# A change to a kernel

A Trainium2 kernel in raw Bass. Each change is traced through the code before it is run; then its result is given, and at the end why.

## The inputs

From the reference program:

~~~python
D_MODEL = 1024
BATCH = 1
SEQ = 256
DEPTH = 2
CHUNK = 64
N_MIXERS = 2
N_A_LAYERS = (DEPTH + 1) // 2
N_B_LAYERS = DEPTH // 2
EPS = 1e-6
RET_HEADS = 4
RET_QK_DIM = D_MODEL // RET_HEADS
RET_V_DIM = 2 * RET_QK_DIM
RET_V_WIDTH = RET_HEADS * RET_V_DIM
RET_IN_WIDTH = 2 * D_MODEL + 2 * RET_V_WIDTH
ROPE_BASE = 10000.0
SGU_BLOCK = 128
SGU_GROUPS = 8
SGU_FFN = 6 * D_MODEL
SGU_HALF = SGU_FFN // 2
SGU_GROUP_DIM = SGU_HALF // SGU_GROUPS
PEER_HEADS = 8
PEER_NKEYS = 128
PEER_EXPERTS = PEER_NKEYS * PEER_NKEYS
PEER_KEY_DIM = 256
PEER_HALF = PEER_KEY_DIM // 2
PEER_TOPK = 16
PEER_TOKEN_BLOCK = 128
DEPTH_2 = 1
MEM_LEN = 256
ATT_WIDTH = D_MODEL // 2
HEAD_DIM = 64
N_ATT_HEADS = ATT_WIDTH // HEAD_DIM
CONV_WIDTH = D_MODEL - ATT_WIDTH
CONV_K = 3
DILATED_PATTERNS = ((128, 1), (512, 4), (2048, 16))
N_MEM_HEADS = 4
MEM_HEAD_DIM = D_MODEL // N_MEM_HEADS
D_FF = 4 * D_MODEL
NORM_EPS = 1e-6
NEG_INF = -1e30
IN_COLS = 3 * ATT_WIDTH + 3 * CONV_WIDTH
def setup_inputs(seed=0):
    out = dict(first_inputs(seed))
    for name, value in second_inputs(seed + 1).items():
        if name != "x":
            out[name + "_2"] = value
    return out
def setup_inputs(seed=0):
    import zlib
    import numpy as np
    out = dict(_drawn_inputs(seed))
    spreads = {}
    factors = {'sgu_b_in': 4.619,
     'sgu_ln_g': 4.043,
     'sgu_ln_b': 7.774,
     'g_mix_2': 3.757,
     'g_attn_out_2': 8.0,
     'g_conv_out_2': 8.0,
     'g_xattn_2': 8.0,
     'g_mem_2': 8.0,
     'g_mlp_2': 4.993,
     'g_final_2': 2.736}
    for name, (base, spread) in spreads.items():
        noise = np.random.default_rng([zlib.crc32(name.encode()), seed]).standard_normal(out[name].shape)
        drawn = base * np.exp(spread * noise) if base else spread * noise
        out[name] = __import__('jax').numpy.asarray(drawn.astype(out[name].dtype))
    for name, factor in factors.items():
        out[name] = (out[name] * factor).astype(out[name].dtype)
    return out
~~~

## The kernel

This version passes the check below. Parts that the changes do not touch are left out, as marked.

~~~python
import collections
from contextlib import ExitStack
import numpy as np
import concourse.bass as bass
from concourse import mybir
F32 = mybir.dt.float32
F32R = mybir.dt.float32r
BF16 = mybir.dt.bfloat16
I32 = mybir.dt.int32
U32 = mybir.dt.uint32
ALU = mybir.AluOpType
ACT = mybir.ActivationFunctionType
AX_X = mybir.AxisListType.X
P = 128
D = 1024
S = 256
TT = S // P
KD = D // P
EPS = 1e-6
CHUNK = 64
RET_HEADS = 4
# ... lines 22 to 32 left out
HEADS = 8
# ... lines 34 to 40 left out
BK = 4
# ... lines 42 to 63 left out
ALL = [(t, g) for t in range(TT) for g in range(2)]
# ... lines 65 to 77 left out
def pick_slots():
    opened = 2 * [{0: (0, 1, 2, 3, 4, 8, 6, 7), OPEN_AT: (5,)}]
    at, before, held = [], [], {}
# ... lines 81 to 92 left out
MODS = [(0, 1), (0, 0), (1, 0), (1, 1), (0, 2), (0, 3), (0, 4), (0, 5), (1, 2), (1, 3), (1, 4), (1, 5)]
# ... lines 94 to 97 left out
def ada_places():
    place, before, held = [], [], {}
# ... lines 100 to 118 left out
    out += [("o_mem", c) for c in range(2)] + [("up", c) for c in range(8)] + [("down", c) for c in range(2)]
    return numbered(out)
def small_in_order():
    def turned(n):
# ... lines 123 to 129 stand in the diff
        out += [("scores", l, c, t) for c in range(4) for t in range(TT)] + mods(7 + 4 * l)
        if l == 1:
            out += turned(6)
        if l == 0:
            out += turned(2) + mods(8, 9)
            out += [("mixed", b) for b in range(CU // 2)] + mods(10)
# ... lines 136 to 143 left out
def two_blocks(nc, w, out):
    MATS = matrices(w)
    blocks, first_block_of = [], {}
# ... lines 147 to 151 left out
        for n, kb in sorted(places, key=lambda place: place[1]) if inner > 1 else places:
            blocks.append(ap[n, kb].rearrange("p (k n) -> p k n", k=BK))
    SUM = sums_in_order()
    SMALL = small_in_order()
# ... lines 156 to 158 left out
    for (name, _, kt, ns) in MATS:
# ... lines 160 to 178 left out
    ADA_AT, ADA_BEFORE = ada_places()
    with ExitStack() as ctx:
        def sb(name, shape, dt=F32):
            return ctx.enter_context(nc.sbuf_tensor(name, shape, dt))
        def sem(name):
            return ctx.enter_context(nc.semaphore(name))
# ... lines 185 to 199 left out
        ones = sb("ones", [P, P])
        junk_base = (nc.sbuf_base + 31) // 32 * 32
        junk = sb("junk", [P, D], BF16)
        ss = sb("ss", [P, TT])
        ms = sb("ms", [P, TT])
        eps = sb("eps", [P, 2])
        root = sb("root", [P, TT])
        rstd = sb("rstd", [P, TT])
        hp = [sb("head_even", [P, 8]), sb("head_odd", [P, 8])]
# ... lines 209 to 220 stand in the diff
        r_qT, r_kT = at("r_qT", 4096, KD, S), at("r_kT", 6144, KD, S)
        r_ygT = (at("r_yg_high", 4096, 16, S, dt=F32R), at("r_yg_low", 8192, 16, S, dt=F32R))
        r_v, r_h, r_g = at("r_v", 8192, TT, 2048), at("r_h", 4096, TT, D), at("r_g", 12288, TT, 2048)
        r_sT, r_decay = at("r_sT", 16384, RET_HEADS, 384), at("r_decay", 17920, RET_HEADS, 384)
# ... lines 225 to 227 left out
        early_raw = [at("early_scores", 6144, BK, BN), nc.alloc_sbuf_tensor_at("early_mod", [P, BK, BN], F32, offset=mod_base + 12288)[:]]
# ... lines 229 to 269 left out
        part, ss_last = ms, hp[1][:, 0:TT]
        final_gain, mix_gain, x_gain, f_gain, out_gain = gain[:, 0, :], mod[:, 1, 1, :], gain[:, 1, :], gain[:, 0, :], gain[:, 1, :]
        pair = [ctx.enter_context(nc.psum_tensor(f"pair{i}", [P, 2, 512], F32)) for i in range(3)]
# ... lines 273 to 275 left out
        t_high = sem("t_high")
        w_used = sem("w_used")
        sum_ready = sem("sum_ready")
        sum_taken = [sem(f"sum_taken{i}") for i in range(3)]
        small_ready = sem("small_ready")
        small_taken = [sem(f"small_taken{i}") for i in range(2)]
        x_in, c_in, cst_in, bias_in = sem("x_in"), sem("c_in"), sem("cst_in"), sem("bias_in")
        rope_in, decay_in = sem("rope_in"), sem("decay_in")
        gain_in = [sem("gain_in0"), sem("gain_in1")]
        mix_gain_in, half_ready, x_half = sem("mix_gain_in"), sem("half_ready"), sem("x_half")
        head_ready, head_taken = sem("head_ready"), sem("head_taken")
# ... lines 287 to 293 stand in the diff
        mod_gain_in, mod_gain_used = sem("mod_gain_in"), sem("mod_gain_used")
        kv_ready, kv_taken, mem_gain_in = sem("kv_ready"), sem("kv_taken"), sem("mem_gain_in")
        rope_ang, rope_raw, rope_ready = sem("rope_ang"), sem("rope_raw"), sem("rope_ready")
        scores_ready = sem("scores_ready")
# ... lines 298 to 318 left out
        def own(eng, step):
            count, pending = [0], {}
            def did(ins, signal=step, value=None):
                if signal is step:
                    count[0] += 1
                    value = count[0]
                ins.then_inc(signal, 1)
                pending[signal.name] = (signal, value)
            def settle():
                for signal, value in pending.values():
                    eng.wait_ge(signal, value)
                pending.clear()
            return did, settle
        def wait_block_free(eng, old):
            if old in ends_sum:
                which, value = ends_sum[old]
                eng.wait_ge(kv_ready if which == "kv" else sum_ready, value)
            else:
                eng.wait_ge(w_used, old + 1 - sum(e <= old for e in ends_sum))
# ... lines 338 to 342 left out
        def taken_small(name):
            i = SMALL[name]
            return small_taken[i % 2], i // 2 + 1
        def sum_of(name):
            return pair[SUM[name] % 3]
        def small_of(name):
            return small[SMALL[name] % 2]
# ... lines 350 to 371 left out
        for j in range(len(ADA_AT)):
            ahead = 3 if j < 6 * KD else 2
            start = R - 1 if j < 6 * KD else first_block_of[("sgu_v", 6)] + 3
            loaded_after[max(start, taken_after[j - ahead] + 2 if j >= ahead else 0)].append(j)
        behind_rows = {first_block_of[("sgu_v", 6)] + 2: TT * PICKS, first_block_of[("w_in", 2)] + 2: 2 * TT * PICKS}
        def load_ada(eng, j):
            (l, part), k, old = MODS[2 + j // KD], j % KD, ADA_BEFORE[j]
# ... lines 379 to 385 stand in the diff
                eng.wait_ge(scores_ready, RET_HEADS)
            eng.dma_start(ada_rows[ADA_AT[j]], w["ada_w"][l, k * P:(k + 1) * P, part * D:(part + 1) * D]).then_inc(ada_landed[j][0], 16)
        def mod_of(v):
            l, part = MODS[v]
            return mod[:, part // 3, part % 3, :]
        def norm_count(n, t):
            return TT * NORM[n] + t + 1
        def h_count(n, t, g):
            return 2 * TT * NORM[n] + (2 * g + t if n in BY_HALVES else 2 * t + g) + 1
        def half(g):
            return slice(g * 512, (g + 1) * 512)
        def wait_mod(eng, v):
            for half in range(2):
                eng.wait_ge(*taken_small(("mod", v, half)))
        block = ctx.enter_context(nc.Block())
        bc = lambda ap, shape: ap.broadcast_to(shape)
# ... lines 402 to 409 stand in the diff
            for i in range(limit):
                if raw_before[i] is not None:
                    wait_block_free(sp, raw_before[i])
                if i in early:
                    l = query_first.index(i - 4 - early[i] + R)
                    if early[i] == R:
                        sp.wait_ge(sum_ready, SUM[("sgu_out", 1) if l else ("ret_out", 1)] + 1)
                    else:
                        sp.wait_ge(h_ready, h_count(1 + 2 * l, 1, 1))
# ... lines 419 to 424 stand in the diff
                    load_ada(sp, j)
            for t in range(TT):
                sp.wait_ge(out_ready, t + 1)
                sp.dma_start(out[0, t * P:(t + 1) * P, :], f_out[:, t, :]).then_inc(out_done, 16)
            sp.wait_ge(out_done, 16 * TT)
        @block.gpsimd
        def _(pool):
            def load_gain(dst, row, signal):
                pool.dma_start(dst, bc(row.rearrange("(a d) -> a d", a=1), [P, D])).then_inc(signal, 16)
            def gathers(l):
                for s in range(TT * PICKS):
# ... lines 436 to 439 left out
                    if s == OPEN_AT:
                        pool.wait_ge(small_ready, SMALL[("scores", l, 3, TT - 1)] + 1)
# ... lines 442 to 450 left out
                    if s == 6:
                        pool.wait_ge(sum_ready, SUM[("query", l, 1)] + 1)
# ... lines 453 to 478 left out
            def load_gain_and_bias(v):
                l, part = MODS[v]
# ... lines 481 to 516 left out
        def _(pe):
# ... lines 518 to 521 left out
            def open_small(name):
                i = SMALL[name]
                if i >= 2:
                    pe.wait_ge(small_taken[i % 2], i // 2)
            def split(i):
                pe.wait_ge(w_low, i + 1)
                return ring_high[:, high_at[i]], raw_lows[raw_at[i]]
            def tile_of(lhs, k, t):
                return lhs[:, t, k, :] if len(lhs.shape) == 4 else lhs[:, k, t * P:(t + 1) * P]
            def tile_product(acc, mat, n, step, kb, lhs, t, first, last):
                high, low = split(block_of(mat, n, step))
                for k in range(BK):
                    kk = kb * BK + k
# ... lines 535 to 539 left out
            def rows_product(name, mat, n, lhs, kt, before=None, apart=0):
# ... lines 541 to 545 left out
                for step in range(len(order) - apart):
# ... lines 547 to 550 left out
                    mm.then_inc(sum_ready if step == end else w_used, 1)
                for t in range(TT if apart else 0):
                    for step in range(len(order) - apart, len(order)):
# ... lines 554 to 556 left out
                        if t == TT - 1:
                            mm.then_inc(sum_ready if step == end else w_used, 1)
                    if t == 0:
                        mm.then_inc(half_ready, 1)
            def columns_product(name, mat, n, rhs, kt=KD, before=None, parts=None, during=None, tiles=range(4)):
                parts = range(kt // BK) if parts is None else parts
                if 0 in parts and 0 in tiles:
                    open_sum(name)
                acc = sum_of(name)
                for kb in parts:
# ... lines 567 to 569 left out
                    high, low = split(i)
                    for nt in tiles:
                        if during and kb == parts[0]:
                            during(nt)
                        for k in range(BK):
                            kk = kb * BK + k
                            n_tile = slice(nt * P, (nt + 1) * P)
                            for j, (a, b) in enumerate(((high, rhs[0]), (high, rhs[1]), (low, rhs[0]))):
                                mm = nc.tensor.matmul(acc[:, nt // 2, nt % 2 * S:(nt % 2 + 1) * S], a[:, k, n_tile], b[:, kk, :],
                                                      start=(kk == 0 and nt % 2 == 0 and j == 0), stop=(kk == kt - 1 and j == 2),
# ... lines 580 to 601 stand in the diff
                for half in range(2):
                    name = ("mod", v, half)
                    open_small(name)
# ... lines 605 to 615 stand in the diff
                open_small(name)
                for _ in range(count):
                    nc.tensor.matmul(small_of(name)[:, :].rearrange("p (a b) -> p a b", b=P), ident[:],
                                     ones[:].unsqueeze(1).broadcast_to([P, 4, P]), start=True, stop=True)
            def keep_warm(name, count):
                open_sum(name)
                for _ in range(count):
                    nc.tensor.matmul(sum_of(name)[:, 0, :].rearrange("p (a b) -> p a b", b=P), ident[:],
                                     ones[:].unsqueeze(1).broadcast_to([P, 4, P]), start=True, stop=True)
            def turn_group(n, h, t, g):
# ... lines 626 to 631 left out
                mm.then_inc(small_ready, 1)
            def turn_rows(n, h, tiles=range(TT)):
                if TT - 1 in tiles:
                    keep_running(("hT", n, tiles[0], 0), FILL.get(n, 0))
# ... lines 636 to 638 left out
            def first_tile(n, name, mat, c, step):
                if step == 0:
                    open_sum(name)
                    for g in range(2):
                        pe.wait_ge(*taken_small(("hT", n, 0, g)))
                tile_product(sum_of(name), mat, c, step, step, hT, 0, step == 0, step == 1)
            def second_tile(n, name, mat, c):
                for step in range(2):
                    pe.wait_ge(*taken_small(("hT", n, 1, step)))
                    tile_product(sum_of(name), mat, c, step, step, hT, 1, step == 0, step == 1).then_inc(sum_ready if step else w_used, 1)
# ... lines 649 to 653 left out
            def parts_of_hT(n):
                def wait(kb):
                    for t in range(TT):
                        pe.wait_ge(*taken_small(("hT", n, t, kb)))
                return wait
            def wait_hT(n):
                for t in range(TT):
# ... lines 661 to 668 stand in the diff
                        sum_mod(SUM_BEFORE[c])
                    rows_product(("ret_in", c), ("ret_in",), c, hT, KD)
                for h in range(RET_HEADS):
                    name = ("ret_s", h)
                    pe.wait_ge(*taken_sum(("ret_in", h // 2)))
                    pe.wait_ge(*taken_sum(("ret_in", 2 + h // 2)))
# ... lines 675 to 682 left out
                    mm.then_inc(small_ready, 1)
                for h in range(RET_HEADS):
# ... lines 685 to 688 left out
                    pe.wait_ge(*taken_sum(("ret_in", 4 + h)))
                    open_sum(name)
                    acc = sum_of(name)
# ... lines 692 to 694 left out
                    nc.tensor.matmul(acc[:, 1, :], r_sT[:, h, S:S + P], vh[:, 1, :], start=False, stop=True)\
                        .then_inc(sum_ready, 1)
                    if h == RET_HEADS - 2:
                        keep_running(("ygT", 0), 5)
                def turn_head(h):
                    pe.wait_ge(yg_ready, h + 1)
                    for b in (2 * h, 2 * h + 1):
# ... lines 702 to 706 left out
                        mm.then_inc(small_ready, 1)
                def next_head(kb):
                    if kb + 1 < RET_HEADS:
                        turn_head(kb + 1)
                    for b in (2 * kb, 2 * kb + 1):
                        pe.wait_ge(*taken_small(("ygT", b)))
# ... lines 713 to 715 left out
            def peer(l):
# ... lines 717 to 721 left out
                def head_product(l, head):
# ... lines 723 to 725 left out
                    for kb in range(2):
                        for t in range(TT):
                            pe.wait_ge(*taken_small(("hT", n, t, kb)))
                        high, low = split(first_block_of[mat + (0,)] + kb)
                        for nt in (2 * head, 2 * head + 1):
                            for k in range(BK):
                                kk = kb * BK + k
                                n_tile = slice(nt * P, (nt + 1) * P)
                                for j, (a, b) in enumerate(((high, hT[0]), (high, hT[1]), (low, hT[0]))):
                                    mm = nc.tensor.matmul(sum_of(name)[:, head, nt % 2 * S:(nt % 2 + 1) * S], a[:, k, n_tile], b[:, kk, :],
                                                          start=(kk == 0 and nt % 2 == 0 and j == 0), stop=(kk == KD - 1 and j == 2),
                                                          skip_group_check=True)
# ... lines 738 to 772 left out
                def between(s):
                    if s == 2:
                        scores(1)
                    if s in range(2, 34, 2):
                        c, kb, nt = 2 + (s - 2) // 16, (s - 2) // 8 % 2, (s - 2) // 2 % 4
# ... lines 778 to 799 left out
                for i in range(UNITS):
# ... lines 801 to 804 left out
                    acc = sum_of(name)
# ... lines 806 to 822 left out
            def memory_block(c, kb):
# ... lines 824 to 829 left out
                acc = pair[kv_pair]
                high, low = split(first_block_of[("mem_kv", c)] + kb)
                for k in range(BK):
                    kk = kb * BK + k
                    if c < 2:
                        for nt in range(4):
                            n_tile = slice(nt * P, (nt + 1) * P)
                            for j, (a, b) in enumerate(((high, hT[0]), (high, hT[1]), (low, hT[0]))):
                                mm = nc.tensor.matmul(acc[:, nt // 2, nt % 2 * S:(nt % 2 + 1) * S], a[:, k, n_tile], b[:, kk, :],
                                                      start=(kk == 0 and nt % 2 == 0 and j == 0), stop=(kk == KD - 1 and j == 2),
                                                      skip_group_check=True)
# ... lines 841 to 968 left out
            def memory():
                def scores(h):
                    name = ("matt", h)
                    open_sum(name)
                    acc = sum_of(name)
# ... lines 974 to 977 left out
                    mm.then_inc(sum_ready, 1)
# ... lines 979 to 981 left out
                def attend(h):
                    pe.wait_ge(*taken_small(("mattT", h)))
# ... lines 984 to 990 left out
                    mm.then_inc(small_ready, 1)
                def later_heads(kb):
# ... lines 993 to 998 left out
                    for h in (2, 3):
                        pe.wait_ge(*taken_small(("matto", h)))
# ... lines 1001 to 1012 left out
                for h in range(2):
                    pe.wait_ge(*taken_small(("matto", h)))
# ... lines 1015 to 1020 left out
            def mlp():
                for c in range(8):
                    columns_product(("up", c), ("up",), c, hT, before=parts_of_hT(8), during=None if c else turn_late(8, b_h))
                for c in range(2):
                    rows_product(("down", c), ("down",), c, f_a, 32, lambda kb: pe.wait_ge(a_low, kb + 1), apart=2 * c)
            pe.wait_ge(ones_ready, 2)
            pe.wait_ge(cst_in, 16)
# ... lines 1028 to 1034 stand in the diff
            peer(1)
            hybrid()
            memory()
            mlp()
        @block.vector
        def _(dve):
# ... lines 1041 to 1044 left out
            def lows(upto):
                while split_blocks[0] <= upto:
                    i = split_blocks[0]
                    dve.wait_ge(w_high, i + 1)
                    did(V.tensor_tensor(raw_lows[raw_at[i]], raws[raw_at[i]], ring_high[:, high_at[i]].bitcast(F32), ALU.subtract),
                        w_low, i + 1)
                    split_blocks[0] += 1
            lowered = [0]
            def low_of(dst, high, full, name=None, signal=(dve_step, None)):
                lowered[0] += 1
                dve.wait_ge(t_high, lowered[0])
                did(V.tensor_tensor(dst, full, high.bitcast(F32), ALU.subtract), *(taken_small(name) if name else signal))
# ... lines 1057 to 1062 left out
            def adas(count):
                for j in range(ada_done[0], ada_done[0] + count):
                    v, k = 2 + j // KD, j % KD
                    rows = ada_rows[ADA_AT[j]]
# ... lines 1067 to 1071 left out
                    if k == KD - 1 and v > 2:
                        dve.wait_ge(small_ready, SMALL[("mod", v - 1, 1)] + 1)
# ... lines 1074 to 1081 left out
            def scale_row(v):
                scaled[0] += 1
                dve.wait_ge(mod_gain_in, 16 * scaled[0])
                for half in range(2):
                    name, part = ("mod", v, half), slice(half * 512, (half + 1) * 512)
                    dve.wait_ge(small_ready, SMALL[name] + 1)
# ... lines 1088 to 1115 left out
            def finish_tile(n, t, h, shift):
                if n in (1, 3) and t == 1:
                    lows_hT(n, ((0, 0), (0, 1)))
                dve.wait_ge(root_ready, norm_count(n, t))
# ... lines 1120 to 1124 left out
            def first_half_scaled(h, scale):
                dve.sem_inc(x_half, 1)
                did(V.tensor_tensor(h[:, :, 0:512], x[:, :, 0:512], bc(scale[:, 0:512].unsqueeze(1), [P, TT, 512]), ALU.mult))
            def wait_tile(name, t):
                if t == 0:
                    dve.wait_ge(half_ready, {("ret_out", 1): 1, ("sgu_out", 1): 2, ("down", 1): 3}[name])
                else:
                    dve.wait_ge(sum_ready, SUM[name] + 1)
            def last_product_and_norm(n, name, tmp, gate, h, scale, shift, shift_mod):
                wait_mod(dve, shift_mod)
                for t in range(TT):
# ... lines 1136 to 1142 left out
                    dve.sem_inc(x_ready, 1)
# ... lines 1144 to 1148 left out
            def product_by_halves(n, name, g, scale):
                dve.wait_ge(sum_ready, SUM[name] + 1)
# ... lines 1151 to 1157 left out
                if g:
                    settle()
                    dve.sem_inc(x_ready, TT)
            def add_product(name, c, tmp, gate=None):
                dve.wait_ge(sum_ready, SUM[name] + 1)
                acc = sum_of(name)
# ... lines 1164 to 1166 left out
                else:
                    did(V.tensor_tensor(tmp, acc[:, :, :], bc(gate[:, c * 512:(c + 1) * 512].unsqueeze(1), [P, TT, 512]), ALU.mult),
                        *taken_sum(name))
                    settle()
                    did(V.tensor_tensor(xc, xc, tmp, ALU.add))
                settle()
            def first_modulations():
# ... lines 1174 to 1214 stand in the diff
                did(V.tensor_copy(r_ang, r_pos))
                settle()
                did(V.tensor_scalar(r_ang, r_ang, col[:, 48:49], None, ALU.mult))
                settle()
# ... lines 1219 to 1231 left out
            def rotate(c):
                name = ("ret_in", c)
                dve.wait_ge(sum_ready, SUM[name] + 1)
                acc = sum_of(name)
# ... lines 1236 to 1247 left out
                did(V.tensor_tensor(d[:, :, 0, :], d[:, :, 0, :], ta, ALU.subtract))
                did(V.tensor_tensor(d[:, :, 1, :], d[:, :, 1, :], tb, ALU.add), rope_ready, c + 1)
                settle()
            def retention():
                for c in range(12):
                    if c == 9:
                        scale_row(3)
# ... lines 1255 to 1260 stand in the diff
                for h in range(RET_HEADS):
                    name = ("ret_s", h)
                    dve.wait_ge(small_ready, SMALL[name] + 1)
                    did(V.tensor_tensor(r_sT[:, h, :], small_of(name)[:, 0:384], r_decay[:, h, :], ALU.mult),
                        *taken_small(name))
                    settle()
                    dve.sem_inc(scores_ready, 1)
# ... lines 1268 to 1273 left out
                for h in range(RET_HEADS):
# ... lines 1275 to 1279 left out
                    dve.wait_ge(*taken_sum(("ret_in", 8 + h)))
# ... lines 1281 to 1287 left out
                    dve.sem_inc(yg_ready, 1)
# ... lines 1289 to 1292 left out
                first = first_block_of[("ret_out", 0)]
# ... lines 1294 to 1303 left out
            def choose(l, i, step):
# ... lines 1305 to 1308 left out
                rows = [p_s[:, h // 2, t, h % 2 * 256 + p * P:h % 2 * 256 + (p + 1) * P] for p in range(2)]
                eqs = [p_eq[:, p, :].rearrange("p (a b) -> p a b", b=TOPK) for p in range(2)]
                chose_before()
                if step == 0:
                    dve.wait_ge(*taken_small(("scores", l, h // 2, t)))
# ... lines 1314 to 1420 left out
            def peer(l):
                n = 1 + 2 * l
                lows_hT(n, ((1, 0), (1, 1)))
                first = query_first[l]
# ... lines 1425 to 1522 left out
            def us_low(b):
                high = s_us[0][:, 2 * b:2 * b + 2, :].rearrange("p f (t i) -> p t f i", i=P)
# ... lines 1525 to 1595 left out
            def hybrid():
                def att_max(b):
                    name, stat = ("att", b), b_stat[:, b % 2]
                    dve.wait_ge(sum_ready, SUM[name] + 1)
                    for t in range(TT):
                        part, keys = slice(t * P, t * P + (t + 1) * P), (t + 1) * P
# ... lines 1602 to 1785 left out
        def _(act):
            did, settle = own(act, act_step)
            A = nc.scalar
            split_blocks = [0]
            def highs(upto):
                while split_blocks[0] <= upto:
                    i = split_blocks[0]
                    if high_before[i] is not None:
                        wait_block_free(act, high_before[i])
                    act.wait_ge(w_in[raw_at[i]], 16 * raw_count[i])
                    did(A.activation(ring_high[:, high_at[i]], raws[raw_at[i]], ACT.Copy), w_high, i + 1)
                    split_blocks[0] += 1
            raised = [0]
# ... lines 1799 to 1821 left out
            def last_half_root(n, t):
                one = slice(t, t + 1)
                act.wait_ge(x_ready, norm_count(n, t))
                square(x[:, t, 512:D], ss_last[:, one])
                did(A.activation(root[:, one], ss_last[:, one], ACT.Sqrt, scale=1.0 / D, bias=part[:, one]), root_ready, norm_count(n, t))
            def tile_root(n, t):
                one = slice(t, t + 1)
                root_table()
                act.wait_ge(x_ready, norm_count(n, t))
# ... lines 1831 to 1850 left out
            def take_hT(n, groups=ALL):
                for t, g in groups:
                    name = ("hT", n, t, g)
                    act.wait_ge(small_ready, SMALL[name] + 1)
                    high_of(hT_high[:, 4 * g:4 * g + 4, t * P:(t + 1) * P],
                            small_of(name)[:, :].rearrange("p (k t) -> p k t", t=P))
            def take_small(name, dst, src):
                act.wait_ge(small_ready, SMALL[name] + 1)
                did(A.activation(dst, src, ACT.Copy), *taken_small(name))
            def take_sum(name, dst, func=ACT.Copy):
                act.wait_ge(sum_ready, SUM[name] + 1)
# ... lines 1862 to 1864 left out
            def take_mod(v):
                for half in range(2):
                    name = ("mod", v, half)
                    take_small(name, mod_of(v)[:, half * 512:(half + 1) * 512], small_of(name)[:, :])
            def retention():
                for c in range(4):
                    highs(block_after(("ret_in",), c))
                    if c == 0:
# ... lines 1873 to 1878 stand in the diff
                    if c == 2:
                        act.wait_ge(h_ready, h_count(0, 1, 1))
                        take_mod(2)
                    take_sum(("ret_in", 4 + c), r_v[:, :, c * 512:(c + 1) * 512])
                for c in range(4):
                    highs(block_after(("ret_in",), 8 + c))
# ... lines 1885 to 1887 left out
                def yg_high(h):
                    for b in (2 * h, 2 * h + 1):
                        act.wait_ge(small_ready, SMALL[("ygT", b)] + 1)
                        high_of(r_ygT[0][:, 2 * b:2 * b + 2, :].rearrange("p f t -> p (f t)"), small_of(("ygT", b))[:, :])
                for h in range(RET_HEADS):
                    act.wait_ge(sum_ready, SUM[("ret_y", h)] + 1)
# ... lines 1894 to 1918 left out
            def peer(l):
# ... lines 1920 to 1930 left out
                first = query_first[l]
# ... lines 1932 to 2084 left out
            def memory():
# ... lines 2086 to 2088 left out
                def exponentials(h):
# ... lines 2090 to 2092 left out
                    for t in range(TT):
                        did(A.activation(n_p[:, h % 2, t, :], sum_of(("matt", h))[:, t, 0:S], ACT.Exp, bias=hp[h % 2][:, 2 + t:3 + t],
                                         scale=rstd[:, t:t + 1], accum_out=hp[h % 2][:, 4 + t:5 + t]), e_ready, 2 * (HEADS + h) + t + 1)
                def turned_and_out(h):
                    for g in (h, h + 1):
                        take_small(("mattT", g), n_pT[:, g % 2, :, :].rearrange("p m t -> p (m t)"), small_of(("mattT", g))[:, :])
                    for g in (h, h + 1):
                        act.wait_ge(small_ready, SMALL[("matto", g)] + 1)
# ... lines 2101 to 2114 left out
            def mlp():
                take_hT(8, ((0, 1), (1, 1)))
                for c in range(8):
                    name = ("up", c)
                    highs(block_after(("up",), c))
                    if c == 0:
                        act.wait_ge(x_ready, norm_count(8, 1))
                        for t in range(TT):
                            square(x[:, t, :], ss[:, t:t + 1])
                        act.sem_inc(root_ready, TT)
                    act.wait_ge(sum_ready, SUM[name] + 1)
# ... lines 2126 to 2129 left out
                    act.sem_inc(relu_ready, 1)
# ... lines 2131 to 2146 left out
            act.sem_inc(root_ready, 1)
            act.dma_start(r_pos, bc(w["positions"], [P, S])).then_inc(rope_in, 16)
            act.wait_ge(rstd_ready, 1)
            for t, g in ALL:
                did(A.activation(r_h[:, t, half(g)], x[:, t, half(g)], ACT.Copy, scale=rstd[:, t:t + 1]), h_ready, h_count(0, t, g))
            for t, g in ALL:
                name = ("hT", 0, t, g)
                take_small(name, r_xT[:, 4 * g:4 * g + 4, t * P:(t + 1) * P], small_of(name)[:, :].rearrange("p (k t) -> p k t", t=P))
            highs(0)
# ... lines 2156 to 2165 stand in the diff
            peer(1)
            hybrid()
            memory()
            mlp()
# ... lines 2170 to 2221 left out
~~~

## The check

Each version is built for the chip and then run in the instruction-level simulator with its race detector on. The run must end, and the outputs must be finite and agree with the reference within bounds. A version can fail by a data race, a semaphore race, a deadlock, NaN or inf, wrong values, a read of memory that it has not written, or a refusal by the build. The simulator fills memory that was never written with NaN and refuses most reads of bytes that still belong to an earlier tile. The race detector takes semaphore waits and drains, with what follows from them, as order. Queue order serves between TensorE's matmuls and transposes, except in the row-tile case below; on another engine it does not order a compute instruction's write after an earlier compute instruction's read, whatever the distance. It also counts as data races, when nothing orders them, two engines on one PSUM bank and 32-partition quadrant, reads included; two matmuls from different row tiles of one tiling mode into one bank and quadrant; and two Pool instructions in which different Q7 cores both read or both write the same 16 partitions, the cores being counted from each operand's start partition. A wait on an engine's compute instruction covers its earlier compute instructions. Most reads of SBUF or PSUM bytes last written under another tensor's name are refused, padding included.

## Change 1, to the kernel above

~~~diff
--- before.py
+++ after.py
@@ -123,7 +123,7 @@
         return [("hT", n, t, g) for t, g in (sorted(ALL, key=lambda p: p[1]) if n in BY_HALVES else ALL)]
     def mods(*vs):
         return [("mod", v, half) for v in vs for half in range(2)]
-    out = turned(0) + [("first_mod", v) for v in range(2)] + mods(2, 3, 4) + [("ret_s", h) for h in range(RET_HEADS)] + mods(5) + [("ygT", b) for b in range(8)] + mods(6)
+    out = turned(0) + [("first_mod", v) for v in range(2)] + [("first_shift",)] + mods(2, 3, 4) + [("ret_s", h) for h in range(RET_HEADS)] + mods(5) + [("ygT", b) for b in range(8)] + mods(6)
     for l in range(2):
         hT = turned(1 + 2 * l)
         out += hT
@@ -209,12 +209,15 @@
         hs = hp[0]
         col = sb("col", [P, 89])
         first_cols = sb("first_cols", [P, 2, KD])
+        shift_parts = sb("shift_parts", [P, KD, 2], F32R)
+        first_fix = sb("first_fix", [P, 4])
         def at(name, offset, *shape, dt=F32):
             assert offset + int(np.prod(shape)) <= ARENA, name
             return nc.alloc_sbuf_tensor_at(name, [P, *shape], dt, offset=arena_base + 4 * offset)[:]
         hT_high, hT_low = at("hT_high", 0, KD, S, dt=F32R), at("hT_low", 2048, KD, S, dt=F32R)
         hT = (hT_high, hT_low)
-        first_rows = [at(f"first{k}", (8192 + 2048 * k) if k < 7 else 2048, 2, D) for k in range(KD)]
+        first_rows = [[at(f"first_scale{k}", (9216 + 2048 * k) if k < 7 else 3072, D) for k in range(KD)],
+                      [at(f"first_shift{k}", (8192 + 2048 * k) if k < 7 else 24576, D) for k in range(KD)]]
         ada_rows = {a: mod[:, a[1] // 3, a[1] % 3, :] if a[0] == "mod" else at(f"ada{a[1]}", a[1], D) for a in sorted(set(ADA_AT))}
         mod_gain, bias_row = gain[:, 0, :], gain[:, 1, :]
         r_xT, r_full = at("r_xT", 6144, KD, S), at("r_full", 4096, KD, S)
@@ -287,7 +290,8 @@
         final_rows, final_sq, final_ms, final_root = sem("final_rows"), sem("final_sq"), sem("final_ms"), sem("final_root")
         c_ready, ones_ready = sem("c_ready"), sem("ones_ready")
         x_ready, root_ready, h_ready = sem("x_ready"), sem("root_ready"), sem("h_ready")
-        first_in = [sem(f"first_in{k}") for k in range(KD)]
+        first_in = [[sem(f"first_in{v}_{k}") for k in range(KD)] for v in range(2)]
+        first_shift_ready, unshifted_used = sem("first_shift_ready"), sem("unshifted_used")
         first_used, rstd_ready, first_cols_ready, first_low = sem("first_used"), sem("rstd_ready"), sem("first_cols_ready"), sem("first_low")
         ada_in = {a: sem(f"ada_in_{a[0]}{a[1]}") for a in ada_rows}
         ada_used, bias_zero = sem("ada_used"), sem("bias_zero")
@@ -379,7 +383,7 @@
             if old is not None:
                 eng.wait_ge(ada_used, old + (1 if old % KD == KD - 1 else 2))
             if j == 0:
-                eng.wait_ge(first_used, KD + 1)
+                eng.wait_ge(first_used, 2 * KD)
             if ADA_AT[j] == ("arena", 21504) and j // KD == 9:
                 eng.wait_ge(v_ready, TT)
             if ADA_AT[j] == ("arena", 17920) and old is None:
@@ -402,8 +406,10 @@
         @block.sync
         def _(sp):
             sp.dma_start(col[:], w["cols"]).then_inc(c_in, 16)
+            def load_first(v, k):
+                sp.dma_start(first_rows[v][k], w["ada_w"][0, k * P:(k + 1) * P, (1 - v) * D:(2 - v) * D]).then_inc(first_in[v][k], 16)
             for k in range(KD):
-                sp.dma_start(first_rows[k].rearrange("p a d -> p (a d)"), w["ada_w"][0, k * P:(k + 1) * P, 0:2 * D]).then_inc(first_in[k], 16)
+                load_first(0, k)
                 if k == 1:
                     sp.dma_start(x[:], w["x"][0].rearrange("(t p) d -> p t d", p=P)).then_inc(x_in, 16)
                     sp.dma_start(ident[:], w["ident"]).then_inc(cst_in, 16)
@@ -419,6 +425,9 @@
                 if i in behind_rows:
                     sp.wait_ge(dot_ready, behind_rows[i])
                 sp.dma_start(raws[raw_at[i]], blocks[i]).then_inc(w_in[raw_at[i]], 16)
+                if i == 1:
+                    for k in range(KD):
+                        load_first(1, k)
                 for j in loaded_after[i]:
                     if j == 6 * KD:
                         sp.wait_ge(x_ready, norm_count(2, 1))
@@ -580,22 +589,41 @@
                                                       skip_group_check=True)
                     if tiles[-1] == 3:
                         mm.then_inc(sum_ready if kb == kt // BK - 1 else w_used, 1)
-            def first_columns_product():
-                name = ("ret_in", 0)
+            def first_columns_product(c):
+                name = ("ret_in", c)
                 open_sum(name)
                 acc = sum_of(name)
                 for kb in range(2):
                     high, low = split(first_block_of[name] + kb)
                     for k in range(BK):
                         kk = kb * BK + k
-                        pe.wait_ge(first_low, kk + 1)
+                        pe.wait_ge(first_low, c * KD + kk + 1)
                         for nt in range(4):
                             n_tile = slice(nt * P, (nt + 1) * P)
                             for j, (a, b) in enumerate(((high, hT[0]), (high, hT[1]), (low, hT[0]))):
                                 mm = nc.tensor.matmul(acc[:, nt // 2, nt % 2 * S:(nt % 2 + 1) * S], a[:, k, n_tile], b[:, kk, :],
                                                       start=(kk == 0 and nt % 2 == 0 and j == 0), stop=(kk == KD - 1 and j == 2),
                                                       skip_group_check=True)
-                    mm.then_inc(sum_ready if kb else w_used, 1)
+                    if c:
+                        mm.then_inc(sum_ready if kb else w_used, 1)
+                    elif kb:
+                        mm.then_inc(unshifted_used, 1)
+            def shift_products():
+                name = ("first_shift",)
+                pe.wait_ge(first_shift_ready, 2)
+                open_small(name)
+                for kb in range(2):
+                    high, low = split(first_block_of[("ret_in", 0)] + kb)
+                    for nt in range(4):
+                        n_tile = slice(nt * P, (nt + 1) * P)
+                        for k in range(BK):
+                            kk = kb * BK + k
+                            for j, part in enumerate((high, low)):
+                                mm = nc.tensor.matmul(small_of(name)[:, 2 * nt:2 * nt + 2], part[:, k, n_tile], shift_parts[:, kk, :],
+                                                      start=(kk == 0 and nt == 0 and j == 0), stop=(kk == KD - 1 and j == 1), skip_group_check=True)
+                    mm.then_inc(small_ready if kb else w_used, 1)
+                pe.wait_ge(small_ready, SMALL[name] + 1)
+                pe.sem_inc(sum_ready, 1)
             def sum_mod(v):
                 pe.wait_ge(ada_used, (v - 1) * KD)
                 rows = summed(v)
@@ -605,11 +633,11 @@
                     nc.tensor.matmul(small_of(name)[:, :], ones[:], rows[:, half * 512:(half + 1) * 512],
                                      start=True, stop=True).then_inc(small_ready, 1)
             def sum_first_columns(v):
-                pe.wait_ge(first_used, KD + v)
+                pe.wait_ge(first_used, KD * (v + 1))
                 name = ("first_mod", v)
                 open_small(name)
                 for f in range(KD):
-                    mm = nc.tensor.matmul(small_of(name)[:, f:f + 1], first_rows[KD - 1][:, 1 - v, f * P:(f + 1) * P], ones[:, 0:1],
+                    mm = nc.tensor.matmul(small_of(name)[:, f:f + 1], first_rows[v][KD - 1][:, f * P:(f + 1) * P], ones[:, 0:1],
                                           start=True, stop=True)
                 mm.then_inc(small_ready, 1)
             def keep_running(name, count):
@@ -661,8 +689,13 @@
                     for g in range(2):
                         pe.wait_ge(*taken_small(("hT", n, t, g)))
             def retention():
-                first_columns_product()
-                for c in range(1, 4):
+                first_columns_product(0)
+                keep_running(("first_mod", 1), 3)
+                sum_first_columns(1)
+                keep_running(("first_shift",), 2)
+                shift_products()
+                first_columns_product(1)
+                for c in range(2, 4):
                     columns_product(("ret_in", c), ("ret_in",), c, hT)
                 for c in range(4, 12):
                     if c in SUM_BEFORE:
@@ -1028,7 +1061,6 @@
             turn_rows(0, r_h)
             keep_running(("first_mod", 0), 4)
             sum_first_columns(0)
-            sum_first_columns(1)
             retention()
             peer(0)
             sgu()
@@ -1174,41 +1206,65 @@
                 bias, row_gain = col[:, 65:81].rearrange("p (a k) -> p a k", k=KD), col[:, 81:89]
                 dve.wait_ge(c_ready, 1)
                 did(V.tensor_scalar(bias[:, 1, :], bias[:, 1, :], 1.0, None, ALU.add))
-                for k in range(KD):
-                    rows, before = [first_rows[i].rearrange("p a d -> p (a d)") for i in (k, k - 1)]
-                    dve.wait_ge(first_in[k], 16)
-                    if k == 0:
-                        did(V.tensor_scalar(rows, rows, col[:, 0:1], None, ALU.mult), first_used, 1)
-                        continue
-                    dve.wait_ge(first_used, k)
-                    if k < KD - 1:
-                        did(V.scalar_tensor_tensor(out=rows, in0=rows, scalar=col[:, k:k + 1], in1=before, op0=ALU.mult, op1=ALU.add),
-                            first_used, k + 1)
-                    if k == 3:
-                        dve.sem_inc(x_ready, TT)
-                        dve.wait_ge(root_ready, norm_count(0, 1))
-                        did(V.reciprocal(rstd[:], root[:]), rstd_ready, 1)
-                for v in range(2):
-                    rows = first_rows[KD - 1][:, 1 - v, :]
-                    did(V.scalar_tensor_tensor(out=rows, in0=rows, scalar=col[:, KD - 1:KD], in1=first_rows[KD - 2][:, 1 - v, :],
-                                               op0=ALU.mult, op1=ALU.add), first_used, KD + v)
-                settle()
-                for v in range(2):
+                def accumulate(v):
+                    for k in range(KD):
+                        rows, done = first_rows[v][k], v * KD + k
+                        dve.wait_ge(first_in[v][k], 16)
+                        if k == 0:
+                            did(V.tensor_scalar(rows, rows, col[:, 0:1], None, ALU.mult), first_used, done + 1)
+                        else:
+                            dve.wait_ge(first_used, done)
+                            did(V.scalar_tensor_tensor(out=rows, in0=rows, scalar=col[:, k:k + 1], in1=first_rows[v][k - 1], op0=ALU.mult, op1=ALU.add),
+                                first_used, done + 1)
+                        if v == 0 and k == 3:
+                            dve.sem_inc(x_ready, TT)
+                            dve.wait_ge(root_ready, norm_count(0, 1))
+                            did(V.reciprocal(rstd[:], root[:]), rstd_ready, 1)
+                def columns_of(v):
                     name = ("first_mod", v)
                     dve.wait_ge(small_ready, SMALL[name] + 1)
                     did(V.tensor_tensor(first_cols[:, v, :], small_of(name)[:, 0:KD], bias[:, 1 - v, :], ALU.add), *taken_small(name))
                     settle()
                     if v == 0:
                         did(V.tensor_tensor(first_cols[:, 0, :], first_cols[:, 0, :], row_gain, ALU.mult))
-                settle()
-                dve.sem_inc(first_cols_ready, 1)
+                        settle()
+                    dve.sem_inc(first_cols_ready, 1)
+                accumulate(0)
+                columns_of(0)
                 lows(0)
                 for k in range(KD):
-                    did(V.tensor_scalar(r_full[:, k, :], r_xT[:, k, :], first_cols[:, 0, k:k + 1], first_cols[:, 1, k:k + 1], ALU.mult, ALU.add))
+                    did(V.tensor_scalar(r_full[:, k, :], r_xT[:, k, :], first_cols[:, 0, k:k + 1], None, ALU.mult))
                     settle()
                     low_of(hT_low[:, k, :], hT_high[:, k, :], r_full[:, k, :], signal=(first_low, k + 1))
                     if k == BK - 1:
                         lows(1)
+                settle()
+                accumulate(1)
+                columns_of(1)
+                did(V.tensor_copy(shift_parts[:, :, 0], first_cols[:, 1, :]), first_shift_ready, 1)
+                settle()
+                did(V.tensor_tensor(shift_parts[:, :, 1], first_cols[:, 1, :], shift_parts[:, :, 0].bitcast(F32), ALU.subtract), first_shift_ready, 2)
+                dve.wait_ge(unshifted_used, 1)
+                for k in range(KD):
+                    did(V.tensor_scalar(r_full[:, k, :], r_xT[:, k, :], first_cols[:, 0, k:k + 1], first_cols[:, 1, k:k + 1], ALU.mult, ALU.add))
+                    settle()
+                    low_of(hT_low[:, k, :], hT_high[:, k, :], r_full[:, k, :], signal=(first_low, KD + k + 1))
+                    if k == BK - 1:
+                        lows(2)
+            def add_first_shift():
+                name = ("first_shift",)
+                acc = sum_of(("ret_in", 0))
+                dve.wait_ge(small_ready, SMALL[name] + 1)
+                parts = small_of(name)[:, 0:8].rearrange("p (n e) -> p n e", e=2)
+                did(V.tensor_copy(first_fix[:], parts[:, :, 0]))
+                settle()
+                did(V.tensor_tensor(first_fix[:], first_fix[:], parts[:, :, 1], ALU.add), *taken_small(name))
+                settle()
+                dve.wait_ge(sum_ready, SUM[("ret_in", 0)] + 1)
+                for nt in range(4):
+                    q = acc[:, nt // 2, nt % 2 * S:(nt % 2 + 1) * S]
+                    did(V.tensor_scalar(q, q, first_fix[:, nt:nt + 1], None, ALU.add))
+                settle()
             def rotary_tables():
                 dve.wait_ge(rope_in, 16)
                 dve.wait_ge(c_in, 16)
@@ -1255,6 +1311,7 @@
                     lows_and_adas(2 * c + 2, (0, 0) if c == 0 else (1, 1) if c < 4 else (1, 2) if c < 10 else (2, 2) if c < 11 else (2, 1))
                     if c == 0:
                         rotary_tables()
+                        add_first_shift()
                     if c < 4:
                         rotate(c)
                 dve.wait_ge(decay_in, 16)
@@ -1873,6 +1930,7 @@
                         act.wait_ge(rope_ang, 1)
                         did(A.activation(r_sin, r_ang, ACT.Sin), rope_raw, 1)
                         did(A.activation(r_cos, r_ang, ACT.Sin, scale=0.5), rope_raw, 2)
+                        act.wait_ge(first_used, 2 * KD)
                         act.dma_start(r_decay, w["decay"].rearrange("h p i -> p h i")).then_inc(decay_in, 16)
                 for c in range(4):
                     highs(block_after(("ret_in",), 4 + c))
@@ -2156,10 +2214,17 @@
             act.wait_ge(first_cols_ready, 1)
             for k in range(KD):
                 raised[0] += 1
+                did(A.activation(hT_high[:, k, :], r_xT[:, k, :], ACT.Copy, scale=first_cols[:, 0, k:k + 1]), t_high, raised[0])
+                if k == BK - 1:
+                    highs(1)
+            act.wait_ge(first_cols_ready, 2)
+            act.wait_ge(unshifted_used, 1)
+            for k in range(KD):
+                raised[0] += 1
                 did(A.activation(hT_high[:, k, :], r_xT[:, k, :], ACT.Identity, scale=first_cols[:, 0, k:k + 1], bias=first_cols[:, 1, k:k + 1]),
                     t_high, raised[0])
                 if k == BK - 1:
-                    highs(1)
+                    highs(2)
             retention()
             peer(0)
             sgu()
~~~

### Trace

1. Hunks in order.
- SMALL: gains `("first_shift",)` between `first_mod` and the mods.
- Buffers: new `shift_parts` [P,8,2] F32R and `first_fix` [P,4]; `first_rows` becomes separate scale and shift rows in the arena.
- Semaphores: `first_in` is doubled; `first_shift_ready` and `unshifted_used` are new. `load_ada` waits `first_used` 16 instead of 9.
- SP: loads the scale rows first and the shift rows after block 1.
- PE: `first_columns_product(c)`, new `shift_products`, changed `sum_first_columns`, reordered `retention`.
- DVE: `accumulate`, `columns_of`, two hT passes, `add_first_shift`.
- ACT: a wait before the `r_decay` DMA, two hT passes, `highs(2)`.

2. Small banks. `turned(0)` is 0..3, `first_mod` 4 and 5, `first_shift` 6, mod 2 is 7 and 8. Index 5 waits `small_taken[1]` >= 2, index 6 waits `small_taken[0]` >= 3, and index 8 waits `small_taken[0]` >= 4. Index 4 is taken in `columns_of(0)`, 5 in `columns_of(1)`, and 6 in `add_first_shift` by the second read of `parts`. All later names flip bank, but the printed readers use `small_of` and `taken_small`. PE issues 4, 5, 6 in that order. The filler for `first_shift` opens bank 0 only after index 4 is taken, so it cannot collide with DVE's read.

3. Arena places, in fp32 elements. Scale rows are at 9216+2048k, the last of these at 21504..22528, and row 7 at 3072..4096. Shift rows are at 8192+2048k, the last at 20480..21504, and row 7 at 24576..25600. The two sets interleave without overlap. `r_full` (4096) and `r_xT` (6144) end at 8192. Scale row 7 shares bytes with `hT_low` for k = 4..7. DVE writes `hT_low` only after `dve.wait_ge(small_ready, SMALL[name] + 1)` in `columns_of(0)`, which follows PE's reads of the row, so this closes. The size of ARENA, the rope tables' places and the list of ada places are left out, so 24576..25600 cannot be checked against them.

4. Later tenants of the shift rows. `r_decay` at 17920..19456 covers shift row 5 and part of scale row 4; `act.wait_ge(first_used, 2 * KD)` orders its DMA after DVE's last use of both. `r_v` at 8192 is written after `sum_ready` for `ret_in` 4, which PE issues after its own `first_used` >= 16. The ada loads wait 16 at j = 0, and SP's order carries that wait on.

5. `first_used`. For v=0, k=0 gives 1; k=1 waits 1 and gives 2; k=7 gives 8. PE waits 8 for v=0. For v=1, k=0 gives 9; k=1 waits `done` = 9; k=7 gives 16, and PE waits 16. The old `settle()` before the read of `bias[:, 1, :]` is gone. Does anything order the in-place +1 before `columns_of(0)`? DVE waits `first_used` 1..7 on instructions after the bias write, and such a wait covers earlier ones. Closed.

6. First pass. ACT waits `first_cols_ready` 1 and writes `hT_high[:, k]` with Copy and a pointer scale, the form also used for `r_h`. DVE writes `r_full`, settles, waits `t_high` k+1 and signals `first_low` k+1. PE waits `first_low` 1..8 and needs `w_low` 1 and 2. `lows(0)` precedes the loop; `lows(1)` comes at k=3, after ACT's `highs(1)` at its k=3. No wait here depends on anything later.

7. Does the second pass overwrite operands still in use? The last unshifted matmul gives `unshifted_used` 1, and both ACT and DVE wait for it. PE matmuls complete in program order, as the Trainium skill's TensorE page states, so all earlier reads of hT are done. DVE settles its reads of `r_full` before `accumulate(1)`. DVE's first-pass reads of `hT_high` finished before `first_low` 8, which PE saw before its last unshifted matmuls. `t_high` and `first_low` continue 9..16, matching `c * KD + kk + 1`. Closed on all three buffers.

8. Is there a cycle? PE after `first_columns_product(0)` needs `first_used` 16. DVE reaches that after pass one and the DMAs on `first_in[1]`. SP issues those after block 1, ahead of any ada load in the same trip, whose j = 0 waits 16. PE then gives `first_mod` 1, DVE gives `first_cols_ready` 2 and `first_shift_ready` 2, and only then waits `unshifted_used`, already on its way. `highs(2)` might need block 0's high slot: `w_used` 1 comes from `shift_products` at kb=0, which needs `w_low` up to 2 at most over both trips. DVE gives `first_shift_ready` before its `lows(2)`. No cycle is found even with two high slots.

9. Block accounting. Blocks 0 and 1 are now read twice. For c=0 the unshifted product gives neither `w_used` nor `sum_ready`; the shift product gives `w_used` at kb=0, and `sum_ready` comes from `pe.sem_inc` after kb=1. Totals stay one per block. A sequencer increment is not a completion signal by itself, the Trainium skill's PSUM page warns; here `pe.wait_ge(small_ready, SMALL[name] + 1)` stands before it, and that increment sits on the last shift matmul. The next `sum_ready` increment comes from a matmul issued afterwards, so value 1 has one source.

10. Shift arithmetic. The filler leaves bits set over the bank. The first matmul, kk=0, nt=0, j=0, has `start` and clears the bits of the whole 2 KiB bank. Then nt=1, 2, 3 overwrite at their first j and accumulate later; kb=1 accumulates for every nt. This is the skill's first idiom for several groups in one bank with disjoint columns 2nt..2nt+1. Column e=0 holds (high+low)·shift_high, and e=1 holds (high+low)·shift_low; their sum is W^T·shift. Every row of `shift_parts` is written by the two DVE instructions before `first_shift_ready` 2, the second after a settle.

11. `add_first_shift` reads `parts` columns 0..7, all written. It adds a [P,1] scalar from `first_fix` to `acc[:, nt // 2, nt % 2 * S:...]`, the same quarter that nt filled. It waits `sum_ready` 1, by which time PE's writes of pair 0 are complete; `ret_in` 1 uses pair 1. The PSUM write is fp32, and each instruction has at most one PSUM tensor input. It settles before `rotate(0)` reads.

12. Block 3 needs `w_low` 4, which DVE's c=0 trip may not give. From PE that trip needs only `sum_ready` 1 and `first_shift`, both issued before `first_columns_product(1)`. DVE reaches the next trip, so PE proceeds.

13. Columns: `(1 - v) * D:(2 - v) * D` gives the scale for v=0 and the shift for v=1, matching `bias[:, 1 - v, :]`. Applying `row_gain` to v=0 alone is unchanged. The c=1 product uses the scaled and shifted hT, and later norm-0 products reuse that hT.

14. Every printed wait closes. The riskiest new access is the overwrite of hT between the two passes, closed by `act.wait_ge(unshifted_used, 1)` and `dve.wait_ge(unshifted_used, 1)`. The residual risk is shift row 7 at 24576: `first_used` 16 precedes PE's read of it, and its possible neighbours are left out. The forecast is a pass.

Verdict before the run: it passes the check (chance of passing: 79 in 100).

### Result

The version failed with a data race.

~~~text
RaceCondition: Single-core race (core 0)
READ(r_xT_75) without proper synchronization with prior op WRITE(r_xT_75) which is Activation instruction #14, but this READ is only synchronized with Activation instructions through #13.
Prior Instruction I-15357 : ACT Activation wait:S[small_ready]>=4 out=[dt.float32@r_xT_75_set+1152:[[2048, 128], [256, 4], [1, 128]]] in=[dt.float32@small1_set:[[512, 128], [1, 512]], 0, 1, 0] func=ActivationFunctionType.Copy  update:S[small_taken1]++1
Current Instruction I-15367 : ACT Activation out=[dt.float32r@hT_high_50_set+1024:[[2048, 128], [1, 256]]] in=[dt.float32@r_xT_75_set+1024:[[2048, 128], [1, 256]], 0, dt.float32@first_cols_set+4:[[16, 128], [1, 1]], 0] func=ActivationFunctionType.Copy  update:S[t_high]++1
~~~

## Trying a fix

The message sets two Activation instructions against each other. Current I-15367 is the first pass's Copy at k = 4: it reads `r_xT` from 1024. Prior I-15357, instruction #14, is the copy of `("hT", 0, 1, 1)`, which writes 128-column runs from 1152 and raises `small_taken1`. Queue order does not cover that read. The old single `first_cols_ready` came after `first_mod` 1, SMALL index 5, whose `open_small` waits `small_taken[1]` >= 2 and so covered #14. The new `dve.sem_inc(first_cols_ready, 1)` per column set lets ACT start after index 4, which waits only `small_taken[0]` >= 2, hence #13. ACT must wait for its own last take, `small_taken[1]` >= 2. Before the first pass this also serves DVE: its k = 4 read follows `t_high` 4. The second pass already follows index 5.

~~~diff
--- before.py
+++ after.py
@@ -2212,4 +2212,5 @@
                 take_small(name, r_xT[:, 4 * g:4 * g + 4, t * P:(t + 1) * P], small_of(name)[:, :].rearrange("p (k t) -> p k t", t=P))
             highs(0)
+            act.wait_ge(*taken_small(("hT", 0, 1, 1)))
             act.wait_ge(first_cols_ready, 1)
             for k in range(KD):
~~~

The wait resolves to `small_taken[1]` >= 2, so instruction #14 and earlier Activation writes are complete before ACT's first pass reads `r_xT`. Index 5's increment follows PE's own wait for 2, so no semaphore race arises; the awaited copies are already issued, so no deadlock. The new risk is only what the early stop hid: the left-out neighbours of shift row 7 at 24576, especially ada places, and the later double pass. A pass is likelier than not. Chance of passing: 73 in 100.

The patched version passed the check.

The run confirms that the added wait closes the race and that nothing behind it fails; the patched version was not run on a chip. It cures the fault with one wait and gives up no part of the change; no other printed place needs mending. "this also serves DVE" is off: DVE needed no help, since `lows(0)` waits `w_high` 1, which ACT raises in `highs(0)`, after the four takes.

## Why change 1 failed

The rule, shown by the message, is that ACT's queue order does not order a read after its own earlier write; a wait or a drain must. Before the change that order was incidental: the bank-reuse wait of `first_mod` 1 reached ACT through PE and DVE. On a chip harm is unclear: the Trainium skill's VectorE page measured stale same-engine reads, but one intervening DVE op removed them, and here several ACT instructions intervene (not run).

The trace in hindsight. Step 6 went wrong. It quoted ACT's first pass as "waits `first_cols_ready` 1 and writes `hT_high[:, k]`" and checked the operand form and the counts, but never asked what orders ACT's own four writes of `r_xT` before ACT reads them.

Step 2 held the deciding number: "Index 5 waits `small_taken[1]` >= 2". It was used only for bank reuse. The first `first_cols_ready` now follows index 4, whose wait, `small_taken[0]` >= 2, the step does not give; the two side by side would have shown that ACT's wait no longer covers the take of index 3.

Step 5 asked this question for the removed DVE `settle()` but not for the moved PE call. Step 14's "Every printed wait closes" looked at the waits that stand in the code, and the fault was one that is missing. The overwrite it ranked as riskiest did close.

To carry over. When a change moves an instruction earlier or later, or splits one signal into two, follow each wait that went with the moved call and ask which earlier reads and writes it ordered before later conflicting accesses, including accesses by the same engine.
